# A change to a kernel

A Trainium2 kernel in raw Bass. Each change is traced through the code before it is run; then its result is given, and at the end why.

## The inputs

From the reference program:

~~~python
D_MODEL = 1024
BATCH = 1
SEQ = 512
DEPTH = 2
HEAD_DIM = 64
N_Q_HEADS = 12
N_KV_HEADS_A = 4
N_MEM_HEADS = 4
N_MEM = 256
MIX_WIDTH = (N_Q_HEADS + N_MEM_HEADS) * HEAD_DIM
W_IN_A = (N_Q_HEADS + 2 * N_KV_HEADS_A + N_MEM_HEADS) * HEAD_DIM
W_IN_B = (3 * N_Q_HEADS + N_MEM_HEADS) * HEAD_DIM
WINDOW = 128
BLOCK = 128
GRID_W = 64
NA_ROWS_MAX = 8
NA_COLS = 16
D_FF = -(-8 * D_MODEL // (3 * 256)) * 256
N_LAYERS_A = (DEPTH + 1) // 2
N_LAYERS_B = DEPTH // 2
EPS = 1e-6
NEG_INF = -1e30
N_META = 16
D_CONV = 512
CONV_A_WIDTH = 3
DN_HEADS = 4
DN_HEAD_DIM = 128
DN_DIM = DN_HEADS * DN_HEAD_DIM
DN_CONV_WIDTH = 4
DN_CHUNK = 64
D_MIX = D_CONV + DN_DIM
IN_DIM = 3 * D_CONV + 4 * DN_DIM + 2 * DN_HEADS
SWA_HEADS = 16
SWA_KV_HEADS = 4
SWA_HEAD_DIM = 64
SWA_WINDOW = 128
SWA_BLOCK = 128
D_FF_2 = 2816
FFN_CONV_WIDTH = 3
N_EVEN = (DEPTH + 1) // 2
N_ODD = DEPTH // 2
_drawn_inputs = setup_inputs
def setup_inputs(seed=0):
    out = dict(first_inputs(seed))
    for name, value in second_inputs(seed + 1).items():
        if name != "x":
            out[name + "_2"] = value
    return out
def setup_inputs(seed=0):
    import zlib
    import numpy as np
    out = dict(_drawn_inputs(seed))
    spreads = {}
    factors = {'norm_mix': 3.776,
     'norm_mem': 8.0,
     'sink_a': 78.351,
     'dn_norm_w_2': 3.446,
     'swa_q_norm_w_2': 8.0,
     'swa_k_norm_w_2': 8.0,
     'swa_sinks_2': 8.0}
    for name, (base, spread) in spreads.items():
        noise = np.random.default_rng([zlib.crc32(name.encode()), seed]).standard_normal(out[name].shape)
        drawn = base * np.exp(spread * noise) if base else spread * noise
        out[name] = __import__('jax').numpy.asarray(drawn.astype(out[name].dtype))
    for name, factor in factors.items():
        out[name] = (out[name] * factor).astype(out[name].dtype)
    return out
~~~

## The kernel

This version passes the check below. Parts that the changes do not touch are left out, as marked.

~~~python
import math
from contextlib import ExitStack, contextmanager
import concourse.bass as bass
from concourse import mybir
P = 128
D = 1024
DT = D // P
META = 16
SEQ = 512
TOK = META + SEQ
HALF = TOK // 2
MEM = 256
HD = 64
FF_T = 2816 // P
FF_G = 2
FF_J = FF_T // FF_G
UP, DOWN = DT, FF_J
EPS = 1e-6
NEG = -1e30
RING = 2
BANK = 512
KEY_STEP = P + META
N_NORM = 10
# ... lines 24 to 30 stand in the diff
MIXED = 6
HEAD_TILES = (8, 9, 0, 1)
ROOT_SET = "natural_log_exp_and_others"
SILU_SET = "silu_and_others"
class Stage:
    def __init__(self, kind, slab0, pair0, tile0, tn0, ffn0, col0, val0, h, blk=None, pre=None, post=None, to=None,
                 nf=None, nv=None, nt=None, blocks=None, bias=None, sink=None, qt=None, kt=None, group=None, y=None,
                 layer=None, conv=None, y2=None, what=None, n=None):
        self.kind, self.blk, self.layer = kind, blk, layer
        self.slab0, self.pair0 = slab0, pair0
        self.tile0, self.tn0, self.ffn0, self.col0, self.val0 = tile0, tn0, ffn0, col0, val0
        self.h, self.to, self.pre, self.post = h, to, pre, post
        self.nf, self.nv = nf, nv
        self.nt, self.blocks, self.bias, self.sink = nt, blocks, bias, sink
        self.qt, self.kt, self.group, self.y = qt, kt, group, y
        self.conv, self.y2, self.what, self.n = conv, y2, what, n
# ... lines 47 to 52 stand in the diff
def plan():
    out = []
    c = dict(slab=0, pair=0, tile=0, tn=0, ffn=0, col=0, val=0)
# ... lines 56 to 60 left out
    def add(kind, **kw):
# ... lines 62 to 64 left out
    def norm(gain, blk, dual=False):
# ... lines 66 to 76 left out
    def tail(gain, blk, layer, conv, following, mixed=False):
# ... lines 78 to 84 left out
        for _ in range(FF_G):
# ... lines 86 to 89 left out
    add("memkv", pre=of_mem, post=norm(1, 1))
    slabs(8, UP)
    c["col"] += 1
# ... lines 93 to 100 stand in the diff
                dict(q=META, nq=P, keys=[(0, KEY_STEP)], chunks=[(0, P, 0), (P, META, 4)], bias="first")]
    for b in range(1, 4):
        s_blocks.append(dict(q=META + P * b, nq=P, keys=[(KEY_STEP * (b - 1), P + KEY_STEP)],
                             chunks=[(0, P, b - 1), (KEY_STEP, P, b), (P, META, 4)], bias="band"))
    proj(10, 2, 1)
    out[-1].queries = (0, 1, 2, 4)
    att(nt=6, blocks=a_blocks, bias="alibi", sink=0, qt=0, kt=6, group=3, y=0, layer=0)
    att(nt=2, blocks=m_blocks, bias=None, sink=None, qt=8, kt=0, group=1, y=6, layer=0)
# ... lines 109 to 115 stand in the diff
    slabs(28, UP)
    c["col"] += 1
# ... lines 118 to 133 left out
CHUNKS = [(0, META)] + [(META + P * b, P) for b in range(4)]
def levels_of(c):
    return [s for s in range(1, LEVELS) if (1 << s) < CHUNKS[c][1]]
def delta_steps():
    tail = dict(pe=["vks", "kt", "vn", "o", "s"], dve=["res", "kd", "s1", "s"], act=["vn", "o"], pool=["ke", "qe"])
    at, seen = {}, {}
    def count(part, engine, c, name):
        seen[part, engine] = seen.get((part, engine), 0) + 1
        at[part, engine, c, name] = seen[part, engine]
    for c, (_, n) in enumerate(CHUNKS):
# ... lines 144 to 160 left out
def build(nc, d):
# ... lines 162 to 166 left out
    with ctx:
        def sb(name, shape, dt=f32):
            return ctx.enter_context(nc.sbuf_tensor(name, shape, dt))
        def sem(name):
            return ctx.enter_context(nc.semaphore(name))
        x = sb("x", [P, DT, TOK])
        raw = sb("raw", [P, RING, DOWN * P])
        w_hi = sb("w_hi", [P, RING, DOWN * P], f32r)
        w_lo = sb("w_lo", [P, RING, DOWN * P], f32r)
# ... lines 176 to 185 stand in the diff
        ffn_taps = vec[:, o:o + 2 * FF_T * 3].rearrange("p (l j k) -> p l j k", l=2, k=3)
        o += 2 * FF_T * 3
# ... lines 188 to 193 left out
        a_log, dt_bias = rows[:, 28:32], rows[:, 32:36]
        sq_sum = sb("sq_sum", [P, TOK])
        rstd = sb("rstd", [P, TOK])
        rstd_col = sb("rstd_col", [P, 8])
# ... lines 198 to 200 left out
        def region(name, words):
            at = nc.sbuf_base
# ... lines 203 to 215 left out
        small = region("small", 13664)
        h_at, wide_at = [0, WIDE], [2 * DT * TOK, 0]
        h_hi, h_lo, act_hi, act_lo, qk, val, y_sb = [], [], [], [], [], [], []
# ... lines 219 to 231 left out
        mem_hi = big("mem_hi", [P, DT, MEM], f32r, wide_at[0] + 14 * TOK)
        mem_lo = big("mem_lo", [P, DT, MEM], f32r)
# ... lines 234 to 240 stand in the diff
        p_t = small("p_t", [P, 2, 2, 4, P])
        n_max = small("n_max", [P, 2, 2])
# ... lines 243 to 256 left out
        sq_sum_f = small("sq_sum_f", [P, TOK])
# ... lines 258 to 268 left out
        dn_cst = small("dn_cst", [P, d["dn_consts"].shape[1]], f32, 12416)
        res, v_new = big("res", four, f32, wide_at[0] + 20 * TOK), big("v_new", four)
# ... lines 271 to 283 stand in the diff
        def chunks(blk):
            return {0: [(0, 0, MEM)], 1: [(0, META, SEQ)], 2: [(0, 0, HALF), (BANK, HALF, HALF)],
                    3: [(0, META - 4, HALF - 6), (BANK, META + HALF - 10, HALF - 6)]}[blk]
        def acc(s, blk):
            v = ps[:, s * 2 * BANK:(s + 1) * 2 * BANK]
            if blk >= 2:
                return v.rearrange("p (c n) -> p c n", c=2)[:, :, 0:chunks(blk)[0][2]]
# ... lines 291 to 296 stand in the diff
            return ps[:, k * BANK:k * BANK + DN_H * n].rearrange("p (h n) -> p h n", h=DN_H)
        split_acc = acc(2, 2)
        def outputs(st):
            return (ym_hi[st.h], ym_lo[st.h]) if st.mixed else (h_hi[st.h], h_lo[st.h])
# ... lines 301 to 304 left out
        mem_loaded, cst_loaded, loaded = sem("mem_loaded"), sem("cst_loaded"), sem("loaded")
        raw_full = [sem(f"raw_full{s}") for s in range(RING)]
        hi_done, lo_done, pe_done = sem("hi_done"), sem("lo_done"), sem("pe_done")
        acc_free = [sem(f"acc_free{s}") for s in range(RING)]
        f_root, f_mean, f_rstd, col_done = (sem(n) for n in ("f_root", "f_mean", "f_rstd", "col_done"))
        sq_ready, sq_added, ssq_done, ln_ready, rstd_ready = (
            sem(n) for n in ("sq_ready", "sq_added", "ssq_done", "ln_ready", "rstd_ready"))
        h_hi_ready, h_ready = sem("h_hi_ready"), sem("h_ready")
        hi_staged, qk_staged, v_staged, s_done, max_ready, p_ready = (
            sem(n) for n in ("hi_staged", "qk_staged", "v_staged", "s_done", "max_ready", "p_ready"))
        pt_done, pv_done, inv_ready, rec_ready = (sem(n) for n in ("pt_done", "pv_done", "inv_ready", "rec_ready"))
        pt_ready = [sem(f"pt_ready{h}") for h in range(2)]
        y_moved, y_ready, y_hi_ready, y_lo_ready = (sem(n) for n in ("y_moved", "y_ready", "y_hi_ready", "y_lo_ready"))
        alibi_full, rpb_full, rpb_masked = sem("alibi_full"), sem("rpb_full"), sem("rpb_masked")
        val_turned, val_kept = sem("val_turned"), sem("val_kept")
        gate_ready, silu_ready, act_hi_ready, act_ready = (
            sem(n) for n in ("gate_ready", "silu_ready", "act_hi_ready", "act_ready"))
# ... lines 322 to 327 stand in the diff
        d_sem = {(part, engine): sem(f"{part}_{engine}") for part in ("pre", "levels", "tail")
                 for engine in ("pe", "dve", "act", "pool")}
        stored = sem("stored")
        N_FIRST, N_LOADS = 2, 6
# ... lines 332 to 337 stand in the diff
        def peeled(loop, n, body):
            body(0)
# ... lines 340 to 366 left out
        class Pair:
            def __init__(self, st, g, pos):
                self.st, self.g, self.pos = st, g, pos
                nb = len(st.blocks)
# ... lines 371 to 384 left out
        def over_pairs(loop, st, body):
            def group(g):
# ... lines 387 to 405 left out
        def _(sp):
# ... lines 407 to 420 left out
            at, seen = RING, {UP: RING, DOWN: 0}
            def stream(upto):
                nonlocal at
                upto = min(upto, n_slabs)
                while at < upto:
# ... lines 426 to 429 left out
                    src, first, q0 = d["slabs8" if size == UP else "slabs11"], seen[size], at // 2
# ... lines 431 to 434 left out
                    at = end
            def load_bias(st, i):
                later = not isinstance(i, int)
                if st.bias == "alibi":
                    read, full = (i - 1) * len(st.blocks) + st.pair0, i * 16
                    dst, src = bias_sb[:, i % 2, :, 0:3 * P], d["alibi"][i]
                    if later or i >= 2:
                        sp.wait_ge(max_ready, 2 * read)
                    if later or i >= 1:
                        sp.wait_ge(alibi_full, full)
# ... lines 445 to 458 stand in the diff
                    sp.wait_ge(y_lo_ready, st.pair0)
                    sp.dma_start(dn_cst[:, :], d["dn_consts"]).then_inc(loaded, 16)
# ... lines 461 to 470 left out
            for m in range(DT):
                sp.wait_ge(acc_free[m % 2], (n_slabs - DT) // 2 + m // 2 + 1)
                sp.dma_start(d["out"][m * P:(m + 1) * P, :], x[:, m, META:TOK]).then_inc(stored, 16)
            sp.wait_ge(stored, 16 * DT)
        @block.gpsimd
        def _(pool):
# ... lines 477 to 483 left out
            at = 0
            def streamed(upto):
                nonlocal at
                at = upto
            def stream(upto):
                nonlocal at
                upto = min(upto, n_slabs)
                while at < upto:
# ... lines 492 to 498 left out
                    at = end
            def prepare(st):
                nb = len(st.blocks)
# ... lines 502 to 517 left out
                def stage_k(i):
                    if st.mixed:
                        read_before(i, s_done)
                        at = i // st.group + st.kt
                        keys = qk[st.h][:, at, META:TOK].rearrange("p (b n) -> p b n", n=P)
# ... lines 523 to 525 left out
                        nc.gpsimd.tensor_copy(hi[:, :, 0:P], keys).then_inc(hi_staged, 1)
# ... lines 527 to 536 left out
                def stage_v(i):
                    read_before(i, pv_done)
                    if st.bias is None:
                        src = mv[:, st.layer, :, bass.ds(i * P, P)]
                    else:
# ... lines 542 to 547 stand in the diff
                                                     vals[0:META, 4, bass.ds((i // st.group) * P, P)])
                    last.then_inc(v_staged, 1)
# ... lines 550 to 562 stand in the diff
                nb = len(st.blocks)
                def y_lo(i, b):
                    c = st.blocks[b]
                    q = slice(c["q"], c["q"] + c["nq"])
# ... lines 567 to 575 stand in the diff
                    chores[0](0)
                    chores[2](0)
                    pool.wait_ge(val_kept, st.val0)
# ... lines 579 to 604 left out
                def tile(i, chores, tile0):
                    for b in range(nb):
                        if b < 4 and chores:
                            chores[b](tile0)
                        if b >= 3:
                            y_lo(i - 1, b - 3)
                        elif not isinstance(i, int) or i >= 2:
                            y_lo(i - 2, b - 3 + nb)
# ... lines 613 to 686 left out
        def _(act):
# ... lines 688 to 770 left out
            def attend(st):
                off = 1 if st.sink is None else 0
                def probs(p, h):
# ... lines 774 to 776 left out
                    if st.bias is None:
                        src, sign = bank(p.halves[h])[0:p.nq, 0:p.n], 1.0
                    nc.scalar.activation(s_h, src, ACT.Exp, bias=n_max[0:p.nq, p.slot, h:h + 1], scale=sign,
# ... lines 780 to 786 stand in the diff
                    src = bank(4 + h).rearrange("p (c n) -> p c n", n=P)
                    last = None
# ... lines 789 to 794 left out
                def turned_both(p):
# ... lines 796 to 801 left out
                    nc.scalar.activation(p_t[0:META, p.slot, :, p.full, 0:p.nq],
                                         bank(6 + p.slot)[0:META, 2 * P:4 * P].rearrange("p (h n) -> p h n", h=2)[:, :, 0:p.nq],
                                         ACT.Copy).then_inc(pt_ready[0], 1)
# ... lines 805 to 822 left out
                def spread(p):
# ... lines 824 to 826 left out
                    nc.scalar.activation(p_rec[0:p.nq, p.slot, :].rearrange("p (h n) -> p h n", h=2),
                                         p_inv[0:p.nq, p.slot, :].unsqueeze(2).to_broadcast([p.nq, 2, HD]),
                                         ACT.Copy).then_inc(rec_ready, 1)
                def move_y(p):
                    act.wait_ge(pv_done, p.count + 1)
                    if counted(p.count - 1):
                        act.wait_ge(y_lo_ready, p.count - 1)
                    nc.scalar.activation(y_sb[st.h][:, p.slot, 0:p.nq], bank(6 + p.slot)[:, 0:p.nq], ACT.Copy)\
# ... lines 835 to 842 stand in the diff
                            probs(p, h)
                            if not h:
# ... lines 845 to 903 left out
            def even(st):
# ... lines 905 to 916 left out
                for i in range(2):
                    for s in range(RING):
                        split_hi(i + (q0 + 7), s)
                    for s in range(RING):
# ... lines 921 to 932 stand in the diff
                    split_hi(q0 + 9 + j // 2, s)
# ... lines 934 to 936 left out
                    nc.scalar.activation(halves_of(root[:, s, :], 2), acc(3, 2), ACT.Ln, bias=eps_col)\
# ... lines 938 to 943 stand in the diff
            def heads_norm(st):
                _, _, scale = tn_segments(st)
                q0 = st.slab0 // 2
                def pair(i):
                    j = 2 * i + st.tn0
                    for s in range(RING):
                        act.wait_ge(acc_free[s], i + q0 + 1)
# ... lines 951 to 964 left out
            def tile_norm(st):
                buf, segs, scale = tn_segments(st)
# ... lines 967 to 1061 left out
        def _(pe):
# ... lines 1063 to 1130 left out
            def mean_squares(st, i):
                for s in range(RING):
                    pe.wait_ge(tn_sq, st.tn0 + 2 * i + s + 1)
                    for po, to, m in chunks(2):
                        last = nc.tensor.matmul(ps[:, (4 + 2 * s) * BANK + po:(4 + 2 * s) * BANK + po + m],
                                                halves, head_sq[:, s, to:to + m], start=True, stop=True)
# ... lines 1137 to 1143 stand in the diff
            def proj_heads(st):
                hi, lo = h_hi[st.h], h_lo[st.h]
# ... lines 1146 to 1169 left out
            def attend(st):
                def scores(p):
# ... lines 1172 to 1175 left out
                    col = 0
# ... lines 1177 to 1196 left out
                def turn_both(p):
# ... lines 1198 to 1200 left out
                    for j, (col, n, _) in enumerate(p.c["chunks"]):
                        for h in range(2):
                            if n == META:
                                to = bank(6 + p.slot)[0:META, (2 + h) * P:(2 + h) * P + p.nq]
# ... lines 1205 to 1233 left out
                def values(p):
# ... lines 1235 to 1239 left out
                    cs = p.c["chunks"]
# ... lines 1241 to 1274 left out
            def ffn(st):
                hi, lo, a_hi, a_lo = h_hi[st.h], h_lo[st.h], act_hi[st.h], act_lo[st.h]
                for g in range(FF_G):
# ... lines 1278 to 1283 left out
                    for s in range(RING):
                        slab(q0 + FF_J, s, st.used, a_hi, a_lo, nb=DOWN, made=act_ready,
                             at=st.ffn0 * FF_T + g * FF_J)
                    many(q0 + FF_J + 1, DT // 2 - 1, st.used, a_hi, a_lo, nb=DOWN)
            def even(st):
                hi, lo = h_hi[st.h], h_lo[st.h]
                q0 = st.slab0 // 2
# ... lines 1291 to 1305 stand in the diff
                    for po, to, m in chunks(2):
# ... lines 1307 to 1312 stand in the diff
                done = st.tn0
                for _, n, _ in segs:
# ... lines 1315 to 1452 left out
        def _(dve):
# ... lines 1454 to 1464 left out
            def wait(sem_, value):
                settle()
                dve.wait_ge(sem_, value)
            def stt(*a, **kw):
                settle()
                busy[0] = True
                return nc.vector.scalar_tensor_tensor(*a, **kw)
            def tt(*a, **kw):
                settle()
                busy[0] = True
                return nc.vector.tensor_tensor(*a, **kw)
# ... lines 1476 to 1479 left out
            def copy(*a, **kw):
                settle()
                busy[0] = True
                return nc.vector.tensor_copy(*a, **kw)
# ... lines 1484 to 1495 left out
            def fill(*a, **kw):
                settle()
                busy[0] = True
                return nc.vector.memset(*a, **kw)
# ... lines 1500 to 1537 left out
            def memkv(st):
# ... lines 1539 to 1546 left out
                for k in range(DT):
                    layer, s = k // 4, k % 2
                    ended(st.slab0 // 2 + k // 2, s)
                    if k % 4 < 2:
                        scaled(mk[:, layer, s, :], acc(s, 0), st.pre).then_inc(acc_free[s], 1)
                    else:
                        if k == 2:
                            root_cols(st)
                        tt(mv[:, layer, :, s * P:(s + 1) * P], acc(s, 0).rearrange("p (b n) -> p b n", b=2),
                           rstd_col[:, 0:2].unsqueeze(2).to_broadcast([P, 2, P]), ALU.mult).then_inc(acc_free[s], 1)
                    if k == 0:
                        clear_sum(st.post)
                        wait(loaded, 16 * N_LOADS)
# ... lines 1560 to 1562 left out
            def proj(st):
                q0 = st.slab0 // 2 + (0 if st.what == "qk" else st.nv // 2)
                q1 = q0 + st.nf // 2 if st.what == "qk" else st.slab0 // 2
# ... lines 1566 to 1576 stand in the diff
                    last.then_inc(val_kept, 1)
                def f_tile(i, s):
# ... lines 1579 to 1585 stand in the diff
                        scaled(out, acc(s, st.blk), st.pre).then_inc(acc_free[s], 1)
                def norm_pair(i):
                    for s in range(RING):
                        j = 2 * i + s
                        tile, g = qk[st.h][:, HEAD_TILES[j], :], k_gain if HEAD_TILES[j] >= 8 else q_gain
                        wait(tn_r, st.tn0 + j + 1)
                        stt(tile, tile, g, head_root[:, s, :], ALU.mult, ALU.mult).then_inc(tn_out, 1)
                if st.what == "qk":
# ... lines 1594 to 1599 left out
                    norm_pair(st.nf // 2 - 1)
                    v_tile(0, 1)
# ... lines 1602 to 1607 stand in the diff
                    for s in range(RING):
                        keep(i - 1, s)
# ... lines 1610 to 1615 left out
            def attend(st):
                def bias(p, h):
                    c = p.c
                    if st.bias in ("alibi", "rpb"):
                        return bias_sb[:, p.tile_slot, h, c["bias"]:c["bias"] + p.n]
                    return {"meta": meta_mask, "first": first_mask, "band": band_mask}[c["bias"]]
                def scores(p):
                    if p.b == 0 and st.bias == "alibi":
                        wait(alibi_full, 16 * p.tile + 16)
                    if p.b == 0 and st.bias == "rpb":
                        wait(rpb_masked, 2 * p.tile + 2)
                    if st.bias is None:
                        wait(s_done, p.count + 1)
                        src = ps[0:p.nq, 2 * p.slot * BANK:2 * (p.slot + 1) * BANK]\
                            .rearrange("p (h n) -> p h n", h=2)[:, :, 0:p.n]
                        reduce(n_max[0:p.nq, p.slot, :], src, AX.X, ALU.max, negate=True).then_inc(max_ready, 2)
                        return
                    if counted(2 * p.count - 2):
                        wait(pt_done, 2 * p.count - 2)
# ... lines 1635 to 1637 left out
                    wait(s_done, p.count + 1)
                    for h in range(2):
                        first = 3e38
                        if st.sink is not None:
                            first = neg_sinks[st.sink][0:p.nq, bass.ds(2 * p.tile + h, 1)]
                        add_least(s_sb[0:p.nq, p.slot, h, 1:1 + p.n], bank(p.halves[h])[0:p.nq, 0:p.n], bias(p, h),
                                  -(HD ** -0.5) if st.bias == "band" else -1.0, first,
                                  n_max[0:p.nq, p.slot, h:h + 1]).then_inc(max_ready, 1)
# ... lines 1646 to 1677 left out
            def residual(q0, blk, nm, to):
                def add(m, i, s):
# ... lines 1680 to 1726 left out
            def taps(out, src, w, sem_, first):
                n = len(w)
                for j in range(n):
# ... lines 1730 to 1733 left out
                    else:
                        wait(sem_, first + j)
# ... lines 1736 to 1738 left out
                return ins
            def even(st):
# ... lines 1741 to 1749 stand in the diff
                tt(halves_of(rstd[:, :], 2), acc(2, 2), halves_of(rstd_f[:, :], 2), ALU.mult)
                tt(rstd[:, :], rstd[:, :], rstd_f[:, :], ALU.mult).then_inc(f_mean, 1)
                wait(f_rstd, 1)
                tt(rstd[:, :], rstd[:, :], rstd_f[:, :], ALU.mult).then_inc(rstd_ready, 1)
                tt(rstd_sq[:, :], rstd[:, :], rstd[:, :], ALU.mult)
                def conv_tile(i):
                    for s in range(RING):
                        ended(i + q0, s)
                        scaled(halves_of(padded[:, s, 3:3 + TOK], 2), acc(s, 2), st.pre).then_inc(acc_free[s], 1)
                        if isinstance(i, int) and s == 0:
                            root_cols(st)
                        if not isinstance(i, int):
                            wait(ev_silu, 2 * i + s - 1)
# ... lines 1763 to 1765 left out
                for j in range(4):
                    ended(q0 + 6 + j // 2, j % 2)
                    scaled(halves_of(zed[:, j, :], 2), acc(j % 2, 2), st.pre).then_inc(acc_free[j % 2], 1)
                    for m in (2 * j, 2 * j + 1):
                        stt(x[:, m, SEQ_T], x[:, m, SEQ_T], gains[:, st.pre.gain - 1, m:m + 1], rstd_f[:, SEQ_T],
# ... lines 1771 to 1781 stand in the diff
                        ALU.mult, ALU.mult).then_inc(tn_out, 1)
                for j in range(4):
                    i = q0 + 8 + j
                    ended(i, 0)
# ... lines 1786 to 1791 stand in the diff
                    taps(acc(2, 2), padded[:, 0, :], [a_taps[:, j, k:k + 1] for k in range(3)], ev_in, 36 + 2 * j)
                    scaled(halves_of(conv_y[:, j, :], 2), acc(2, 2), st.pre)
                    l2_tile(2 * j + 1)
                wait(ba_act, 4)
# ... lines 1796 to 1800 left out
                for j in range(4):
                    ended(q0 + 12 + j // 2, j % 2)
                    v = halves_of(conv_y[:, j, :], 2)
                    tt(v, v, acc(j % 2, 2), ALU.mult).then_inc(acc_free[j % 2], 1)
            def tile_norm(st):
                buf, segs, _ = tn_segments(st)
# ... lines 1807 to 1910 left out
def constants():
    import numpy as np
    p, c = np.arange(P)[:, None], np.arange(P)[None, :]
    zero = lambda ok: np.where(ok, 0.0, NEG)
    parts = []
    for s in range(1, LEVELS - 1):
        parts.append((p >> (s + 1) == c >> (s + 1)) & ((p >> s) & 1 == 0) & ((c >> s) & 1 == 1))
    parts.append((p >> 1 == c >> 1) & (p % 2 == 1) & (c % 2 == 0))
    parts.append((p >> 1 == c >> 1) & (p % 2 == 0) & (c % 2 == 1))
# ... lines 1920 to 1929 stand in the diff
    consts = np.concatenate([np.asarray(a, np.float32) for a in parts], axis=1)
    dist = np.abs(np.arange(P)[:, None] + P - np.arange(3 * P)[None, :])
# ... lines 1932 to 1935 left out
def kernel(x, mem, norm_mix, norm_ffn, norm_mem, norm_final, w_in_a, sink_a, w_in_b, rpb_b, w_mem_kv, w_out,
# ... lines 1937 to 1949 left out
    def ffn_slabs(up, down):
        gate, val = slabs_of(up[:, :FF_T * P]), slabs_of(up[:, FF_T * P:])
# ... lines 1952 to 1975 left out
    queries = slabs_of(cols_of(swa_wq_2[0], order3))
# ... lines 1977 to 1984 left out
    vectors = np.concatenate(
        [per_feature(np.asarray(g)[:, None]) for g in gains]
# ... lines 1987 to 1993 stand in the diff
        "consts": consts, "dn_consts": dn_consts, "alibi": alibi, "vectors": vectors, "rpb": rpb,
# ... lines 1995 to 2006 left out
~~~

## The check

Each version is built for the chip and then run in the instruction-level simulator with its race detector on. The run must end, and the outputs must be finite and agree with the reference within bounds. A version can fail by a data race, a semaphore race, a deadlock, NaN or inf, wrong values, a read of memory that it has not written, or a refusal by the build. The simulator fills memory that was never written with NaN and refuses most reads of bytes that still belong to an earlier tile.

## Change 1, to the kernel above

~~~diff
--- before.py
+++ after.py
@@ -24,7 +24,10 @@
 L0_PAIRS = [(0, 3), (1, 4), (2, 5), (6, 9), (7, 10), (8, 11)]
 L3_PAIRS = [(0, 4), (1, 5), (2, 6), (3, 7), (8, 12), (9, 13), (10, 14), (11, 15)]
 RPB_R, RPB_C, GRID = 15, 31, 64
-RPB_W = 2 * GRID - 1
+ROWS, REACH = SEQ // GRID, 8
+BAND = P + 2 * REACH * ROWS
+EDGE = BAND - REACH * ROWS
+SHIFT = REACH * ROWS
 DN_H = 4
 LEVELS = 7
 SIDE = P // 2
@@ -47,6 +50,7 @@
         self.queries = None
         self.mixed = False
         self.gate = self.used = blk
+        self.by_cols = False
 class Norm:
     def __init__(self, n, sq0, gain, blk, dual=False):
         self.n, self.sq0, self.gain, self.blk, self.dual = n, sq0, gain, blk, dual
@@ -93,8 +97,12 @@
     a_blocks = [dict(q=META + P * b, nq=P, keys=[(META + P * max(b - 1, 0), P * (min(b + 1, 3) - max(b - 1, 0) + 1))],
                      chunks=[(P * i, P, max(b - 1, 0) + i) for i in range(min(b + 1, 3) - max(b - 1, 0) + 1)],
                      bias=P if b == 0 else 0) for b in range(4)]
-    n_blocks = [dict(q=META + P * b, nq=P, keys=[(META, SEQ)], chunks=[(P * i, P, i) for i in range(4)],
-                     bias=(RPB_R // 2 - 1 - 2 * b) * GRID) for b in range(4)]
+    n_blocks = [dict(q=META, nq=P, keys=[(META, EDGE)], chunks=[(SHIFT, P, 0), (0, SHIFT, 3)], bias=BAND)]
+    for b in (1, 2):
+        n_blocks.append(dict(q=META + P * b, nq=P, keys=[(META + P * b - SHIFT, BAND)],
+                             chunks=[(0, P, b - 1), (P, P, b)], bias=0))
+    n_blocks.append(dict(q=META + P * 3, nq=P, keys=[(TOK - EDGE, EDGE)], chunks=[(0, P, 2), (P, SHIFT, 4)],
+                         bias=BAND + EDGE))
     m_blocks = [dict(q=META + P * b, nq=P, keys=[(0, MEM)], chunks=[(P * i, P, i) for i in range(2)], bias=0)
                 for b in range(4)]
     s_blocks = [dict(q=0, nq=META, keys=[(P, META)], chunks=[(0, META, 4)], bias="meta"),
@@ -109,7 +117,9 @@
     tail(2, 1, 0, False, (3, 1))
     proj(14, 6, 1)
     out[-1].queries = (0, 1, 2, 6)
+    out[-1].by_cols = True
     att(nt=6, blocks=n_blocks, bias="rpb", sink=None, qt=0, kt=6, group=1, y=0, layer=1)
+    out[-1].by_cols = True
     att(nt=2, blocks=m_blocks, bias=None, sink=None, qt=12, kt=0, group=1, y=6, layer=1)
     tail(4, 1, 1, False, (6, 2, True))
     add("even", pre=norms[-1], what="l2")
@@ -176,10 +186,11 @@
         cst = sb("cst", [P, d["consts"].shape[1]])
         ident, ones, halves, tri = (cst[:, i * P:(i + 1) * P] for i in range(4))
         o = 4 * P
-        grid_mask = cst[:, o:o + GRID]
-        band_mask = cst[:, o + GRID:o + GRID + 2 * P + META]
-        first_mask = cst[:, o + GRID + 2 * P + META:o + GRID + 3 * P + 2 * META]
-        meta_mask = cst[0:META, o + GRID + 3 * P + 2 * META:o + GRID + 3 * P + 3 * META]
+        grid_mask = cst[:, o:o + BAND + 2 * EDGE]
+        o += BAND + 2 * EDGE
+        band_mask = cst[:, o:o + 2 * P + META]
+        first_mask = cst[:, o + 2 * P + META:o + 3 * P + 2 * META]
+        meta_mask = cst[0:META, o + 3 * P + 2 * META:o + 3 * P + 3 * META]
         vec = sb("vec", [P, d["vectors"].shape[1]])
         gains = vec[:, 0:N_NORM * DT].rearrange("p (n m) -> p n m", n=N_NORM)
         o = N_NORM * DT
@@ -234,7 +245,7 @@
         qkv = big("qkv", [P, 12, TOK], f32, wide_at[0])
         zed = big("zed", [P, DN_H, TOK])
         conv_y = big("conv_y", [P, 4, TOK])
-        bias_sb = small("bias_sb", [P, 2, 2, (RPB_R - 1) * GRID], f32, 0)
+        bias_sb = small("bias_sb", [P, 2, 2, BAND + 2 * EDGE], f32, 0)
         head_sq, head_root = small("head_sq", [P, 2, TOK], f32, 0), small("head_root", [P, 2, TOK])
         v_f = small("v_f", [P, 2, TOK])
         s_sb = small("s_sb", [P, 2, 2, 514], f32, 3584)
@@ -271,13 +282,14 @@
         level_mask = [dn_cst[:, i * SIDE:(i + 1) * SIDE] for i in range(LEVELS + 1)]
         first_level, first_level_t, side_ident = level_mask[LEVELS - 2:]
         ba = sb("ba", [P, 5, 8])
-        rpb_raw = sb("rpb_raw", [P, 2, RPB_R - 1, GRID])
+        rpb_raw = sb("rpb_raw", [P, 2, BAND])
         dn_s = sb("dn_s", [P, 4, 5, DN_H])
         gate, beta = sb("gate", [P, 5, DN_H]), sb("beta", [P, 5, DN_H])
         dcol, dlast, ea = (sb(n, [P, DN_H]) for n in ("dcol", "dlast", "ea"))
         elasts = sb("elast", [P, 3, DN_H])
         w_ba = sb("w_ba", [P, DT, 8])
-        w_ba_hi, w_ba_lo = sb("w_ba_hi", [P, DT, 8], f32r), sb("w_ba_lo", [P, DT, 8], f32r)
+        w_ba_both = sb("w_ba_both", [P, DT, 16], f32r)
+        ba_fold = sb("ba_fold", [16, 8])
         ps = ctx.enter_context(nc.psum_tensor("ps", [P, 8 * BANK], f32))
         def bank(k):
             return ps[:, k * BANK:(k + 1) * BANK]
@@ -291,6 +303,12 @@
             return v[:, 0:chunks(blk)[0][2]]
         def halves_of(t, blk):
             return t.rearrange("p (c n) -> p c n", c=2) if blk >= 2 else t
+        def in_cols(t):
+            return t.rearrange("p (c r) -> p r c", r=ROWS)
+        def in_rows(t):
+            return t.rearrange("p (r c) -> p r c", r=ROWS)
+        def block_rows(t, b):
+            return in_rows(t)[:, :, b * P // ROWS:(b + 1) * P // ROWS]
         def span(blk):
             return slice(chunks(blk)[0][1], chunks(blk)[-1][1] + chunks(blk)[-1][2])
         def quad(k, n):
@@ -322,6 +340,7 @@
         padded_zero = sem("padded_zero")
         ev_in, ev_tap, ev_conv, ev_silu = (sem(n) for n in ("ev_in", "ev_tap", "ev_conv", "ev_silu"))
         ba_done, ba_dve, ba_act, gate_made = sem("ba_done"), sem("ba_dve"), sem("ba_act"), sem("gate_made")
+        ba_kept, ba_turned = sem("ba_kept"), sem("ba_turned")
         tn_sq, tn_ms, tn_rt, tn_r, tn_out = (sem(n) for n in ("tn_sq", "tn_ms", "tn_rt", "tn_r", "tn_out"))
         head_step, head_ready, head_hi, head_lo, gated_hi, gated_lo = (
             sem(n) for n in ("head_step", "head_ready", "head_hi", "head_lo", "gated_hi", "gated_lo"))
@@ -332,6 +351,7 @@
         META_T, SEQ_T = slice(0, META), slice(META, TOK)
         COLS = {0: [(0, P), (P, P)], 1: [(META + P * b, P) for b in range(4)],
                 2: [(META + P * b, P) for b in range(4)] + [(0, META)]}
+        COLS["cols"] = [(META + SHIFT + P * b, P) for b in range(3)] + [(META, SHIFT), (TOK - SHIFT, SHIFT)]
         col_bank = bank(7)[:, 300:340].rearrange("p (c n) -> p c n", n=8)
         dn_at = delta_steps()
         PIECES = 6
@@ -445,14 +465,8 @@
                     sp.dma_start(dst, src).then_inc(alibi_full, 16)
                     return
                 if later or i >= 1:
-                    sp.wait_ge(rpb_masked, i * 2)
-                for h in range(2):
-                    for r in range(2):
-                        src = d["rpb"]
-                        off = (2 * i + h) * (RPB_R * RPB_W) + (1 - r) * RPB_W
-                        sp.dma_start(rpb_raw[64 * r:64 * r + 64, h, :, :],
-                                     bass.AP(src.tensor, off, [[1, GRID], [RPB_W, RPB_R - 1], [1, GRID]]))\
-                            .then_inc(rpb_full, 16)
+                    sp.wait_ge(rpb_masked, i * 3)
+                sp.dma_start(rpb_raw[:, :, :], d["rpb"][i]).then_inc(rpb_full, 16)
             for n, st in enumerate(stages):
                 if st.kind == "even":
                     stream(st.slab0)
@@ -542,6 +556,8 @@
                         vals = val_m[st.h] if st.mixed else val[st.h]
                         src = vals[:, 0:4, bass.ds((i // st.group) * P, P)]
                     n = 2 if st.bias is None else 4
+                    if st.by_cols:
+                        src, n = val[st.h][:, :, bass.ds((i // st.group) * P, P)], 5
                     last = nc.gpsimd.tensor_copy(v_st[:, i % 2, 0:n, :], src)
                     if st.mixed:
                         last = nc.gpsimd.tensor_copy(v_st[0:META, i % 2, 4, :],
@@ -550,13 +566,13 @@
                 def mask(i):
                     if st.bias != "rpb":
                         return
-                    pool.wait_ge(rpb_full, i * 64 + 64)
+                    pool.wait_ge(rpb_full, i * 16 + 16)
                     if not isinstance(i, int) or (i - 1) * nb + st.pair0 >= 1:
                         pool.wait_ge(max_ready, 2 * ((i - 1) * nb + st.pair0))
-                    for h in range(2):
+                    for at, k0, n in ((0, 0, BAND), (BAND, BAND - EDGE, EDGE), (BAND + EDGE, 0, EDGE)):
                         nc.gpsimd.tensor_tensor(
-                            bias_sb[:, i % 2, h, :].rearrange("p (r c) -> p r c", c=GRID), rpb_raw[:, h, :, ::-1],
-                            grid_mask.unsqueeze(1).to_broadcast([P, RPB_R - 1, GRID]), ALU.add)\
+                            bias_sb[:, i % 2, :, at:at + n], rpb_raw[:, :, k0:k0 + n],
+                            grid_mask[:, at:at + n].unsqueeze(1).to_broadcast([P, 2, n]), ALU.add)\
                             .then_inc(rpb_masked, 1)
                 return [stage_k, stage_v, stage_q] if st.mixed else [stage_q, stage_k, stage_v, mask]
             def attend(st, nxt, nv):
@@ -567,9 +583,12 @@
                     k = i * nb + (b + st.pair0)
                     pool.wait_ge(y_hi_ready, k + 1)
                     hi, lo = outputs(st)
-                    nc.gpsimd.tensor_tensor(lo[:, st.y + i, q], y_sb[st.h][:, (i * nb + b) % 2, 0:c["nq"]],
-                                            hi[:, st.y + i, q].bitcast(f32), ALU.subtract)\
-                        .then_inc(y_lo_ready, 1)
+                    y = y_sb[st.h][:, (i * nb + b) % 2, 0:c["nq"]]
+                    to, rounded = lo[:, st.y + i, q], hi[:, st.y + i, q]
+                    if st.by_cols:
+                        y = in_cols(y)
+                        to, rounded = (block_rows(v[:, st.y + i, SEQ_T], b) for v in (lo, hi))
+                    nc.gpsimd.tensor_tensor(to, y, rounded.bitcast(f32), ALU.subtract).then_inc(y_lo_ready, 1)
                 chores = prepare(st)
                 if st.mixed:
                     pool.wait_ge(tn_out, st.tn0 - 2)
@@ -780,7 +799,7 @@
                                          accum_out=p_sum[0:p.nq, p.slot, h:h + 1]).then_inc(p_ready, 1)
                 def turned(p, h):
                     cs = p.c["chunks"]
-                    full = sum(1 for ch in cs if ch[1] == P)
+                    full = len(cs) if st.by_cols else p.full
                     act.wait_ge(pt_done, 2 * p.count + h + 1)
                     if counted(p.count - 1):
                         act.wait_ge(pv_done, p.count - 1)
@@ -835,8 +854,10 @@
                         .then_inc(y_moved, 1)
                 def y_hi(p):
                     act.wait_ge(y_ready, p.count + 1)
-                    nc.scalar.activation(outputs(st)[0][:, st.y + p.tile, p.q], y_sb[st.h][:, p.slot, 0:p.nq],
-                                         ACT.Copy).then_inc(y_hi_ready, 1)
+                    to, y = outputs(st)[0][:, st.y + p.tile, p.q], y_sb[st.h][:, p.slot, 0:p.nq]
+                    if st.by_cols:
+                        to, y = block_rows(outputs(st)[0][:, st.y + p.tile, SEQ_T], p.b), in_cols(y)
+                    nc.scalar.activation(to, y, ACT.Copy).then_inc(y_hi_ready, 1)
                 def step(p):
                     for h in range(2):
                         if st.mixed:
@@ -921,12 +942,13 @@
                         act.wait_ge(acc_free[s], i + (q0 + 7))
                         nc.scalar.activation(zed[:, 2 * i + s, :], zed[:, 2 * i + s, :], ACT.Silu)
                 act.preload_act_table_set(ROOT_SET)
-                act.wait_ge(ba_dve, 4)
-                nc.scalar.activation(dn_s[:, 1, :, :], ba[:, :, 0:DN_H], ACT.Exp, scale=-1.0).then_inc(ba_act, 1)
-                nc.scalar.activation(dn_s[:, 3, :, :], dn_s[:, 2, :, :], ACT.Exp).then_inc(ba_act, 1)
-                nc.scalar.activation(ea[:, :], a_log, ACT.Exp).then_inc(ba_act, 1)
-                act.wait_ge(ba_act, 2)
-                nc.scalar.activation(dn_s[:, 3, :, :], dn_s[:, 3, :, :], ACT.Ln, bias=1.0).then_inc(ba_act, 1)
+                def gates():
+                    act.wait_ge(ba_dve, 4)
+                    nc.scalar.activation(dn_s[:, 1, :, :], ba[:, :, 0:DN_H], ACT.Exp, scale=-1.0).then_inc(ba_act, 1)
+                    nc.scalar.activation(dn_s[:, 3, :, :], dn_s[:, 2, :, :], ACT.Exp).then_inc(ba_act, 1)
+                    nc.scalar.activation(ea[:, :], a_log, ACT.Exp).then_inc(ba_act, 1)
+                    act.wait_ge(ba_act, 2)
+                    nc.scalar.activation(dn_s[:, 3, :, :], dn_s[:, 3, :, :], ACT.Ln, bias=1.0).then_inc(ba_act, 1)
                 for j in range(8):
                     s = j % 2
                     nc.scalar.activation(sq[:, s, :], qkv[:, j, :], ACT.Square).then_inc(tn_sq, 1)
@@ -938,6 +960,8 @@
                         .then_inc(tn_rt, 1)
                     act.wait_ge(tn_rt, st.tn0 + j + 1)
                     nc.scalar.activation(root[:, s, :], root[:, s, :], ACT.Exp, scale=-0.5).then_inc(tn_r, 1)
+                    if j == 0:
+                        gates()
                 for i in (13, 14):
                     for s in range(RING):
                         split_hi(q0 + i, s)
@@ -1137,7 +1161,7 @@
                     last.then_inc(tn_ms, 1)
             def turn_values(st, q, i, s):
                 pe.wait_ge(acc_free[s], q + 1)
-                for j, (t0, n) in enumerate(COLS[st.blk]):
+                for j, (t0, n) in enumerate(COLS["cols" if st.by_cols else st.blk]):
                     last = nc.tensor.transpose(ps[0:n, (4 + 2 * s) * BANK + j * P:(4 + 2 * s) * BANK + (j + 1) * P],
                                                v_f[:, s, t0:t0 + n], ident)
                 last.then_inc(val_turned, 1)
@@ -1291,15 +1315,12 @@
                 first_pair(st, 2, hi, lo)
                 many(q0 + 1, 7, 2, hi, lo)
                 pe.wait_ge(ba_dve, 2)
-                for c in range(5):
-                    n, t0 = (META, 0) if c == 0 else (P, META + P * (c - 1))
-                    for k in range(DT):
-                        for w, a in ((w_ba_hi, hi), (w_ba_hi, lo), (w_ba_lo, hi)):
-                            last = nc.tensor.matmul(bank(4)[0:n, 8 * c:8 * c + 8], a[:, k, t0:t0 + n], w[:, k, :],
-                                                    start=(k == 0 and w is w_ba_hi and a is hi),
-                                                    stop=(k == DT - 1 and w is w_ba_lo))
+                for k in range(DT):
+                    for a in (hi, lo):
+                        for c, (_, to, n) in enumerate(chunks(2)):
+                            last = nc.tensor.matmul(split_acc[0:16, c, :], w_ba_both[:, k, :], a[:, k, to:to + n],
+                                                    start=(k == 0 and a is hi), stop=(k == DT - 1 and a is lo))
                 last.then_inc(ba_done, 1)
-                pe.wait_ge(ba_dve, 4)
                 for j in range(8):
                     slab(q0 + 8 + j // 2, j % 2, 2, hi, lo)
                     pe.wait_ge(tn_sq, st.tn0 + j + 1)
@@ -1307,6 +1328,12 @@
                         last = nc.tensor.matmul(ps[:, 6 * BANK + po:6 * BANK + po + m], ones, sq[:, j % 2, to:to + m],
                                                 start=True, stop=True)
                     last.then_inc(tn_ms, 1)
+                    if j == 0:
+                        pe.wait_ge(ba_kept, 1)
+                        for c, (t0, n) in enumerate(CHUNKS):
+                            last = nc.tensor.matmul(bank(4)[0:n, 8 * c:8 * c + 8], sq_sum_f[0:16, t0:t0 + n], ba_fold[:, :],
+                                                    start=True, stop=True)
+                        last.then_inc(ba_turned, 1)
                 many(q0 + 12, 2, 2, hi, lo)
             def tile_norm(st):
                 buf, segs, _ = tn_segments(st)
@@ -1566,11 +1593,20 @@
                 wait(rstd_ready, st.pre.n + 1)
                 def v_tile(i, s):
                     ended(i + q1, s)
+                    if st.by_cols:
+                        tt(in_cols(v_f[:, s, SEQ_T]), in_rows(acc(s, 1)), in_rows(rstd[:, SEQ_T]), ALU.mult)\
+                            .then_inc(acc_free[s], 1)
+                        return
                     scaled(halves_of(v_f[:, s, span(st.blk)], st.blk), acc(s, st.blk), st.pre).then_inc(acc_free[s], 1)
                 def keep(i, s):
                     wait(val_turned, st.val0 + 2 * i + s + 1)
                     f = slice((2 * i + s) * P, (2 * i + s + 1) * P)
                     vals = val_m[st.h] if st.what == "qk" else val[st.h]
+                    if st.by_cols:
+                        copy(vals[:, 0:3, f], bank(4 + 2 * s)[:, 0:3 * P].rearrange("p (b n) -> p b n", b=3))
+                        copy(vals[0:SHIFT, 3, f], bank(4 + 2 * s)[0:SHIFT, 3 * P:4 * P])
+                        copy(vals[0:SHIFT, 4, f], bank(5 + 2 * s)[0:SHIFT, 0:P]).then_inc(val_kept, 1)
+                        return
                     last = copy(vals[:, 0:4, f], bank(4 + 2 * s).rearrange("p (b n) -> p b n", b=4))
                     if st.blk == 2:
                         last = copy(vals[0:META, 4, f], bank(5 + 2 * s)[0:META, 0:P])
@@ -1579,7 +1615,10 @@
                     ended(i + q0, s)
                     tile = HEAD_TILES[2 * i + s] if st.what == "qk" else 2 * i + s
                     out = halves_of(qk[st.h][:, tile, span(st.blk)], st.blk)
-                    if i in st.queries:
+                    if st.by_cols and tile < 12:
+                        stt(in_cols(out), in_rows(acc(s, 1)), HD ** -0.5 if i in st.queries else 1.0,
+                            in_rows(rstd[:, SEQ_T]), ALU.mult, ALU.mult).then_inc(acc_free[s], 1)
+                    elif i in st.queries:
                         stt(out, acc(s, st.blk), HD ** -0.5, rstd[:, span(st.blk)], ALU.mult, ALU.mult)\
                             .then_inc(acc_free[s], 1)
                     else:
@@ -1602,6 +1641,8 @@
                     for s in range(RING):
                         keep(0, s)
                     return
+                if st.by_cols:
+                    fill(val[st.h][SHIFT:P, 3:5, :], 0.0)
                 for s in range(RING):
                     v_tile(0, s)
                 for i in range(1, st.nv // 2):
@@ -1741,9 +1782,10 @@
                 q0 = st.slab0 // 2
                 for s in range(RING):
                     fill(padded[:, s, 0:3], 0.0).then_inc(padded_zero, 1)
-                copy(w_ba_hi[:, :, :], w_ba[:, :, :]).then_inc(ba_dve, 1)
+                copy(w_ba_both[:, :, 0:8], w_ba[:, :, :]).then_inc(ba_dve, 1)
                 wait(ba_dve, 1)
-                tt(w_ba_lo[:, :, :], w_ba[:, :, :], w_ba_hi[:, :, :].bitcast(f32), ALU.subtract)\
+                tt(ba_fold[:, :], ident[0:16, 0:8], ident[0:16, 8:16], ALU.add)
+                tt(w_ba_both[:, :, 8:16], w_ba[:, :, :], w_ba_both[:, :, 0:8].bitcast(f32), ALU.subtract)\
                     .then_inc(ba_dve, 1)
                 wait(padded_zero, 2)
                 wait(f_root, 2)
@@ -1771,11 +1813,14 @@
                             ALU.mult, ALU.mult)
                 fill(ba[:, :, :], 0.0).then_inc(ba_dve, 1)
                 wait(ba_done, 1)
-                tt(ba[0:META, 0, :], bank(4)[0:META, 0:8], rstd_col[0:META, 4:5].to_broadcast([META, 8]), ALU.mult)
-                tt(ba[:, 1:5, :], bank(4)[:, 8:40].rearrange("p (c n) -> p c n", n=8),
-                   rstd_col[:, 0:4].unsqueeze(2).to_broadcast([P, 4, 8]), ALU.mult)
-                tt(dn_s[:, 0, :, :], ba[:, :, DN_H:8], dt_bias.unsqueeze(1).to_broadcast([P, 5, DN_H]), ALU.add)
-                stt(dn_s[:, 2, :, :], dn_s[:, 0, :, :], -1.0, dn_s[:, 0, :, :], ALU.mult, ALU.min).then_inc(ba_dve, 1)
+                copy(halves_of(sq_sum_f[0:16, :], 2), split_acc[0:16]).then_inc(ba_kept, 1)
+                def gates():
+                    wait(ba_turned, 1)
+                    tt(ba[0:META, 0, :], bank(4)[0:META, 0:8], rstd_col[0:META, 4:5].to_broadcast([META, 8]), ALU.mult)
+                    tt(ba[:, 1:5, :], bank(4)[:, 8:40].rearrange("p (c n) -> p c n", n=8),
+                       rstd_col[:, 0:4].unsqueeze(2).to_broadcast([P, 4, 8]), ALU.mult)
+                    tt(dn_s[:, 0, :, :], ba[:, :, DN_H:8], dt_bias.unsqueeze(1).to_broadcast([P, 5, DN_H]), ALU.add)
+                    stt(dn_s[:, 2, :, :], dn_s[:, 0, :, :], -1.0, dn_s[:, 0, :, :], ALU.mult, ALU.min).then_inc(ba_dve, 1)
                 def l2_tile(j):
                     wait(tn_r, st.tn0 + j + 1)
                     stt(qkv[:, j, :], qkv[:, j, :], float(P) ** -0.5 if j < 4 else 1.0, root[:, j % 2, :],
@@ -1786,6 +1831,8 @@
                     tt(halves_of(prod[:, :], 2), acc(0, 2), halves_of(rstd_sq[:, :], 2), ALU.mult)\
                         .then_inc(acc_free[0], 1)
                     l2_tile(2 * j)
+                    if j == 0:
+                        gates()
                     ended(i, 1)
                     tt(halves_of(padded[:, 0, 3:3 + TOK], 2), halves_of(prod[:, :], 2), acc(1, 2), ALU.mult)\
                         .then_inc(acc_free[1], 1)
@@ -1920,10 +1967,12 @@
     parts.append(p == c)
     dn_consts = np.concatenate([np.asarray(a[:, :SIDE] | a[:, SIDE:], np.float32) for a in parts], axis=1)
     parts = [p == c, np.ones((P, P)), p // HD == c // HD, p <= c]
-    col = np.arange(GRID)
-    start = np.clip(col - 8, 0, GRID - 16)
-    inside = (col[None, :] >= start[:, None]) & (col[None, :] < start[:, None] + 16)
-    parts.append(zero(np.tile(inside, (2, 1))))
+    near = P // ROWS
+    for b, first, n in ((1, near - REACH, BAND), (0, 0, EDGE), (3, GRID - EDGE // ROWS, EDGE)):
+        col = b * near + np.arange(P)[:, None] // ROWS
+        at = first + np.arange(n)[None, :] // ROWS
+        start = np.clip(col - REACH, 0, GRID - 2 * REACH)
+        parts.append(zero((at >= start) & (at < start + 2 * REACH)))
     prev, cur = zero(c > p), zero(c <= p)
     meta = np.zeros((P, META))
     parts += [prev, meta, cur, cur, meta, zero(np.arange(META)[None, :] <= p)]
@@ -1987,7 +2036,10 @@
         + [per_feature(np.asarray(w).T) for w in (*ffn_conv_w_2, conv_a_w_2[0], dn_conv_w_2[0])]
         + [np.asarray(dn_norm_w_2[0])[:, None], two(swa_q_norm_w_2[0]), two(swa_k_norm_w_2[0]),
            np.full((P, 1), EPS, np.float32)], axis=1)
-    rpb = np.pad(rpb_b[0][:, :, ::-1], ((0, 0), (0, 0), (GRID - 16, GRID - 16)))
+    q_at, k_at = np.arange(P)[:, None], np.arange(BAND)[None, :]
+    across = np.clip(k_at // ROWS - REACH - q_at // ROWS, -(RPB_C // 2), RPB_C // 2) + RPB_C // 2
+    rpb = np.asarray(rpb_b[0])[:, k_at % ROWS - q_at % ROWS + RPB_R // 2, across]
+    rpb = rpb.reshape(6, 2, P, BAND).transpose(0, 2, 1, 3)
     arrays = {
         "x": x[0].T, "mem": mem[0].T, "meta": meta_tokens_2.T,
         "slabs8": np.concatenate(eight), "slabs11": np.concatenate(eleven),
~~~

### Trace

1. Hunks, in order.
 - Constants: ROWS = 512/64 = 8, BAND = 256, EDGE = 192, SHIFT = 64.
 - `by_cols` is added to Stage and set on the layer-1 proj and rpb attend.
 - `n_blocks` gets narrower keys, with bias offsets 256, 0, 0, 448.
 - `grid_mask` becomes 640 wide. `bias_sb` goes from 896 to 640 per head, and `rpb_raw` from 1792 to 512 words.
 - `w_ba_both`, `ba_fold`, semaphores `ba_kept` and `ba_turned`, the view helpers and `COLS["cols"]` are new.
 - SP `load_bias` issues one DMA of 16 instead of four.
 - Pool `stage_v` copies five blocks. `mask` issues three adds instead of two, on `rpb_full` and `rpb_masked`. `y_lo` uses permuted views.
 - ACT: `turned`, `y_hi`, and `gates` moved inside the l2 loop.
 - PE: `turn_values`, and ba computed into `split_acc` (banks 4 and 5), then folded into bank 4.
 - DVE: `v_tile`, `keep`, `f_tile`, the zero fill of `val`, and the ba copy and gates.
 - Host: masks and the rpb table.

2. Do the key blocks line up with the turned values? `COLS["cols"]` gives blocks 0..2 at META+64, META+192 and META+320, block 3 at META (64 long) and block 4 at TOK-64.
 - Query block 0: keys META..META+191, chunks (64,128,0) and (0,64,3). They match.
 - Query block 1: keys from META+64, blocks 0 and 1. Query block 2: from META+192, blocks 1 and 2.
 - Query block 3: keys from 528-192 = 336 = META+320, block 2, then META+448 = TOK-64, block 4.
 All four match.

3. Do the keys cover the windows? Query block 1 holds grid columns 16..31, which need 8..38; the keys hold 8..39. Block 0 needs 0..22 and holds 0..23. Block 3 needs 40..63 and holds 40..63. Block 2 repeats block 1's relative mask without clipping. Covered.

4. Is the table's sign kept? The old path resolves to row `krow - qrow + 7` and column `kcol - qcol + 15`. The new table has `k_at % ROWS - q_at % ROWS + RPB_R // 2` and, for a band starting 8 columns before the block, `k_at // ROWS - REACH - q_at // ROWS` plus 15. For block 0 the add reads from k0 = 64, which shifts the key by 8 columns, as needed. For block 3, k0 = 0 and the first key column is 40 = 48-8. The final shape [6, 128, 2, 256] makes `d["rpb"][i]` a [128, 2, 256] source for `rpb_raw`. Values agree.

5. Does `load_bias` count correctly? Tile i raises `rpb_full` by 16, and Pool waits for `i * 16 + 16`. Each `mask(i)` raises `rpb_masked` three times, and SP waits for `i * 3` before overwriting `rpb_raw`. Tile 1 waits for 3, all of tile 0's adds. Consistent.

6. Who else waits on `rpb_masked`? The DVE in `scores`:
 `if p.b == 0 and st.bias == "rpb":`
 `wait(rpb_masked, 2 * p.tile + 2)`
 This line is printed outside every hunk, so the old factor of two remains. Pool now increments per tile for columns 0..255, then 256..447, then 448..639.
 - Tile 0: DVE waits for 2. Block 0 reads `bias_sb` at 256..447, the second add, which is covered. Block 3 reads 448..639, the third add, which this wait does not cover.
 - Tile 1: DVE waits for 4. Three increments belong to tile 0 and one to tile 1's first add. Block 0 reads 256..447 of slot 1, whose second add brings the count to 5. Not covered.
 - Tile 2: DVE waits for 6, already reached when tile 1's adds finish. None of tile 2's adds (7, 8, 9) is covered, and slot 0 still holds tile 0's bias.
 - Tile 5: DVE waits for 12, reached after tile 3. None of tile 5's adds (16, 17, 18) is covered.

7. Can some other wait order the read after the adds? `scores` also waits on `s_done`, whose matmul needs the staged queries and keys. For the unmixed stage the chores are `[stage_q, stage_k, stage_v, mask]`, and the query and key staging for a tile is issued before its `mask` and says nothing about it. `pt_done` at `2 * p.count - 2` concerns earlier pairs. The route back through Pool is `y_lo_ready`. In `tile`, `chores[3]` comes just before `y_lo(i - 1, 0)`. ACT's `move_y(p)` waits for `p.count - 1`, so it sees y_lo only through pair `p.count - 2`. For count 4i to be ordered, y_lo of pair 4i-4 must be known, which requires `move_y(4i-2)` to precede DVE's scores at 4i. The lines placing `move_y` in ACT's loop are left out, but no printed wait gives that order. The engines run independently, as the Trainium skill's big-picture page states, so only semaphores order Pool's write against DVE's read. The read is unordered.

8. Is this a semaphore race instead? All increments of `rpb_masked` come from Pool, and the wait is merely met too early. The conflicting object is the bytes of `bias_sb`: a Pool write and a DVE read.

9. Does the ba rework fail earlier? PE accumulates into `split_acc[0:16]`. Rows 0..7 carry the high weights and 8..15 the low. DVE copies to `sq_sum_f[0:16]` and raises `ba_kept`. PE waits for it before overwriting bank 4, and raises `ba_turned`. DVE's `gates` waits for that and brings `ba_dve` to 4, for which ACT waits. DVE reaches `gates` after `l2_tile(0)`, which needs `tn_r` of j = 0, and ACT issues that before its own `gates`. No cycle. `ba_fold` sums rows p and p+8 through `ident`. Operands fit one bank per matmul (264 columns). This stage also lies after the rpb attend.

10. Other new accesses. `turned` copies all 128 partitions of a 64-row chunk; the stale half lies in a PSUM range that earlier alibi transposes wrote. `fill(val[st.h][SHIFT:P, 3:5, :], 0.0)` zeroes the upper rows of value blocks 3 and 4, which `stage_v` copies whole. The declared width of `val` is left out, so index 4 cannot be confirmed. The permuted `y_hi` and `y_lo` views are both [128, 8, 16]. `rpb_raw` shrinks by 5120 bytes and `cst` grows by 2304, so space falls.

11. Weighing: the under-counted wait leaves every tile from 1 on reading bias that no printed semaphore orders, and tile 2 may use tile 0's bias. Wrong values would follow when Pool lags, but the race detector should meet the unordered write and read first. The forecast is a data race on `bias_sb`, with an unseen `val` width the lesser risk.

Verdict before the run: it fails with a data race (chance of passing: 4 in 100).

### Result

The version failed with a data race.

~~~text
RaceCondition: Single-core race (core 0)
READ(bias_sb_75) without proper synchronization with prior op WRITE(bias_sb_75) which is Pool instruction #309, but this READ is only synchronized with Pool instructions through #308.
Prior Instruction I-1281 :  PL TensorTensor out=[dt.float32@bias_sb_75_set+448:[[2560, 128], [640, 2], [1, 192]]] in=[dt.float32@rpb_raw_set:[[512, 128], [256, 2], [1, 192]], dt.float32@cst_set+960:[[1584, 128], [0, 2], [1, 192]]] op=AluOpType.add  update:S[rpb_masked]++1
Current Instruction I-16118 : DVE TENSOR_TENSOR_REDUCE_ADD_MIN wait:S[s_done]>=36 out=[dt.float32@s_sb_79_set+1029:[[2056, 128], [1, 192]], dt.float32@n_max_81_set+2:[[4, 128], [1, 1]]] in=[dt.float32@ps_set+1024:[[4096, 128], [1, 192]], dt.float32@bias_sb_75_set+448:[[2560, 128], [1, 192]], 300000000000000000000000000000000000000, -1] isa_opcode=174 verify=True op_name=TENSOR_TENSOR_REDUCE_ADD_MIN rd1_en=True subdim=0 shape=CustomDveShape.TTSS imm2=0.0 row=1 perf_max=0 stateful=False 
~~~

## Trying a fix

Step 6 found it. DVE's block 3 of tile 0 reads `bias_sb` from 448; its `s_done` wait of 36 belongs to that pair. `wait(rpb_masked, 2 * p.tile + 2)` covers Pool only through #308, not the third add, #309. The wait must count three adds per tile.

~~~diff
--- before.py
+++ after.py
@@ -1665,5 +1665,5 @@
                         wait(alibi_full, 16 * p.tile + 16)
                     if p.b == 0 and st.bias == "rpb":
-                        wait(rpb_masked, 2 * p.tile + 2)
+                        wait(rpb_masked, 3 * p.tile + 3)
                     if st.bias is None:
                         wait(s_done, p.count + 1)
~~~

Tile i now waits for 3i + 3, the count once all three of its adds are done, so no block of it reads early. Pool's adds wait only for the DMA and for `max_ready` of earlier tiles, and SP waits for `i * 3`, so no cycle of waits appears. The remaining risk is a second fault the race hid: the stale half of a 64-key chunk in `turned`, the size of `val`, or the later gate rework. Passing is likely. Chance of passing: 85 in 100.

The patched version passed the check.

The run confirms that the three-add count closes the race and that no second fault hid behind it in the simulator; the patched version was not run on a chip. The patch cures the fault and keeps all of the change. The wait stands at block 0, which reads 256..447, so that block also waits for the third add, which block 3 needs. The try named only the waits printed in `mask`; on Pool's queue the adds also stand behind earlier chores and `y_lo`, which waits for `y_hi_ready`. That no deadlock follows rests on the passing run, since part of that queue is left out. No other printed wait on `rpb_masked` needs mending.

## Why change 1 failed

The rule is that a wait for at least a count orders a reader only after the increments that the count covers. The Trainium skill's big-picture page gives the ground for it: engines run independently and synchronize only through semaphores.

Before the change, Pool made two adds per tile, one per head, so `2 * p.tile + 2` covered the tile's whole bias.

With three adds per tile and the old wait, a chip may read stale or unfinished bias; how often was not run.

The trace in hindsight. Step 6 decided it: it already had the third add uncovered for block 3 of tile 0.

Step 11 names tiles from 1 on and leaves out tile 0, the one reported, though step 6 had it.

Step 7 rested partly on left-out lines (the order of `move_y`, the argument passed to `chores[b]`), and argued only for block 0 of later tiles. Step 10's claim about stale PSUM rows also rested on left-out lines.

The patched version keeps the rest of the change and passes, so the doubt about the width of `val` at index 4, and the key blocks, bias table and ba rework, are settled as far as the check reaches in the simulator.

To carry over. When a change alters how many increments one tile gives a semaphore, recompute every wait on that semaphore, including those the diff does not print, and check for the first tile and a later one that the count covers the last write the reader uses.
